# A change to a kernel

A Trainium2 kernel in raw Bass for eight cores. Each change is traced through the code before it is run; then its result is given, and at the end why.

## The inputs

From the reference program:

~~~python
D_MODEL = 1024
BATCH = 4
SEQ = 8192
DEPTH = 1
D_FF = 2816
D_CONV = D_MODEL // 2
D_POOL = D_MODEL - D_CONV
CONV_WIDTH = 31
POOL_WINDOWS = (2, 4, 8, 16)
N_POOL_GROUPS = len(POOL_WINDOWS)
POOL_GROUP = D_POOL // N_POOL_GROUPS
D_IN = 2 * D_CONV + D_POOL
RMS_EPS = 1e-6
LN_EPS = 1e-5
FFN_RES_WEIGHT = 0.5
def setup_inputs(seed: int = 0) -> dict:
    key = jax.random.key(seed)
    ks = jax.random.split(key, 24)
    f32 = jnp.float32
    def nrm(k, shape, fan_in):
        return jax.random.normal(k, shape, f32) * (fan_in ** -0.5)
    def gain(k, n):
        return 1.0 + 0.02 * jax.random.normal(k, (n,), f32)
    def bias(k, n):
        return 0.02 * jax.random.normal(k, (n,), f32)
    return {
        "x": jax.random.normal(ks[0], (BATCH, SEQ, D_MODEL), f32),
        "ffn1_norm": gain(ks[1], D_MODEL),
        "ffn1_w_gate": nrm(ks[2], (D_MODEL, D_FF), D_MODEL),
        "ffn1_w_up": nrm(ks[3], (D_MODEL, D_FF), D_MODEL),
        "ffn1_w_down": nrm(ks[4], (D_FF, D_MODEL), D_FF),
        "mix_norm": gain(ks[5], D_MODEL),
        "w_in": nrm(ks[6], (D_MODEL, D_IN), D_MODEL),
        "conv_dw": nrm(ks[7], (CONV_WIDTH, D_CONV), CONV_WIDTH),
        "conv_dw_b": bias(ks[8], D_CONV),
        "conv_ln_g": gain(ks[9], D_CONV),
        "conv_ln_b": bias(ks[10], D_CONV),
        "conv_pw": nrm(ks[11], (D_CONV, D_CONV), D_CONV),
        "pool_w": nrm(ks[12], (N_POOL_GROUPS, POOL_GROUP, POOL_GROUP), POOL_GROUP),
        "pool_scale": gain(ks[13], D_POOL),
        "w_out": nrm(ks[14], (D_CONV + D_POOL, D_MODEL), D_CONV + D_POOL),
        "ffn2_norm": gain(ks[15], D_MODEL),
        "ffn2_w_gate": nrm(ks[16], (D_MODEL, D_FF), D_MODEL),
        "ffn2_w_up": nrm(ks[17], (D_MODEL, D_FF), D_MODEL),
        "ffn2_w_down": nrm(ks[18], (D_FF, D_MODEL), D_FF),
        "final_norm": gain(ks[19], D_MODEL),
    }
~~~

## The kernel

This version passes the check below. Parts that the changes do not touch are left out, as marked.

~~~python
import numpy as np
import concourse.bass as bass
import concourse.mybir as mybir
from concourse.bass_utils import run_bass_kernel_spmd
F32 = mybir.dt.float32
BF16 = mybir.dt.bfloat16
AF = mybir.ActivationFunctionType
ALU = mybir.AluOpType
D_MODEL = 1024
D_FF = 2816
D_CONV = 512
CONV_W = 31
KC = 8
FCH = 11
CC = 4
HALO = 32
SUBW = 512
TT = 1024
NSLOT = 6
NBANK = 8
NTMP = 3
NSQ = 3
NX = 3
NFIRST = 4
RMS_EPS = 1e-6
LN_EPS = 1e-5
PH = 4
TP = SUBW // PH
HT = HALO // PH
GR = 16
LAG = 9
CG = LAG * 128
V_FFN1, V_MIX, V_FFN2, V_FIN = 0, 8, 16, 24
V_NORM = (V_FFN1, V_MIX, V_FFN2, V_FIN)
V_CB, V_LNG, V_LNB, V_PSC = 32, 48, 64, 80
NV = 84
A, B, H = 0, 1, 2
SUB_N = (SUBW, SUBW, HALO)
GROUPS = ((0, 4), (4, 4), (8, 3))
class Once:
    def __init__(self, eng):
        self.eng, self.got = eng, {}
    def wait_ge(self, s, v):
        if self.got.get(s.name, 0) < v:
            self.got[s.name] = v
            self.eng.wait_ge(s, v)
def schedule(nt):
    out = []
    def sq(j, n, s, c0, c1):
        for c in range(c0, c1):
            out.append(("sq", j, n, s, c))
    def ffn(j, f, subs, hooks):
        if f == 0 and j == 0:
            blocks = GROUPS
        else:
            blocks = ((0, 8), (8, 3))
        def up(s, fc):
            out.append(("up", j, f, s, fc))
            behind(("up", s, fc))
        def behind(key):
            for st in hooks.get(key, ()):
                if st[0] == "sq":
                    sq(*st[1:])
                else:
                    out.append(st)
        for c0, nf in blocks:
            for s in subs:
                for fc in range(c0, c0 + nf):
                    up(s, fc)
        for dg in range(2):
            for s in subs:
                for dl in range(4):
                    out.append(("down", j, f, s, 0, dg * 4 + dl))
        for g0, nf in GROUPS:
            for s in subs:
                for fi in range(nf):
                    up(s, FCH + g0 + fi)
        for s in subs:
            for dc in range(KC):
                out.append(("down", j, f, s, 1, dc))
                if dc > 0:
                    sq(j, 1 if f == 0 else 3, s, dc - 1, dc)
                behind(("down", s, dc))
            sq(j, 1 if f == 0 else 3, s, KC - 1, KC)
    for j in range(nt):
        subs = (A, B, H) if j == 0 else (A, B)
        hooks = {("down", B, 0): [("norm", j, 1, A)], ("down", B, 1): [("h", j, 1, A)]}
        if j == 0:
            for s in subs:
                out.append(("load", 0, s))
            sq(0, 0, A, 0, KC)
            out.append(("norm", 0, 0, A))
            out.append(("h", 0, 0, A))
            hooks[("up", A, 3)] = [("sq", 0, 0, B, 0, KC), ("norm", 0, 0, B), ("h", 0, 0, B)]
            hooks[("up", B, 0)] = [("sq", 0, 0, H, 0, KC)]
            hooks[("up", B, 2)] = [("norm", 0, 0, H)]
            hooks[("up", B, 3)] = [("h", 0, 0, H)]
            hooks[("down", H, 0)] = [("norm", 0, 1, B)]
            hooks[("down", H, 1)] = [("h", 0, 1, B)]
        else:
            hooks[("up", A, 0)] = [("norm", j - 1, 3, B)]
            hooks[("up", A, 1)] = [("out", j - 1, B)]
            hooks[("up", A, 4)] = [("sq", j, 0, B, 0, 4)]
            hooks[("up", A, 5)] = [("sq", j, 0, B, 4, KC)]
            hooks[("up", A, 6)] = [("norm", j, 0, B), ("h", j, 0, B)]
        ffn(j, 0, subs, hooks)
        def ag(s, c):
            out.append(("ag", j, s, c))
        def p(s, c):
            out.append(("p", j, s, c))
        last = H if j == 0 else B
        ag(A, 0)
        ag(A, 1)
        out.append(("rl", j, A, 0))
# ... lines 115 to 169 left out
            out.append(("wq", j, A, dc))
        for dc in range(KC):
            out.append(("wo", j, A, dc))
            if dc in (1, 2):
                out.append(("st", j, B, dc - 1))
            if dc > 0:
                sq(j, 2, A, dc - 1, dc)
        sq(j, 2, A, KC - 1, KC)
        out.append(("conv", j, B, 2))
        out.append(("conv", j, B, 3))
        out.append(("norm", j, 2, A))
        out.append(("evac", j, B, 2))
        out.append(("evac", j, B, 3))
        out.append(("h", j, 2, A))
        wo_b = [("wq", j, B, dc) for dc in range(4)]
        for dc in range(KC):
            wo_b.append(("wo", j, B, dc))
            if dc > 0:
                wo_b.append(("sq", j, 2, B, dc - 1, dc))
        wo_b.append(("sq", j, 2, B, KC - 1, KC))
        if j + 1 < nt:
            wo_b.append(("load", j + 1, A))
        hooks = {("up", A, 1): [("st", j, B, 2), ("st", j, B, 3), ("lna", j, B)],
                 ("up", A, 2): [("lnq", j, B, 0), ("yw", j, B, 0)],
                 ("up", A, 3): [("lnq", j, B, 1), ("yw", j, B, 1), ("yr", j, B, 0)],
                 ("up", A, 4): [("lnq", j, B, 2), ("yw", j, B, 2), ("yr", j, B, 1), ("lnq", j, B, 3), ("yw", j, B, 3),
                                ("yr", j, B, 2), ("yr", j, B, 3)],
                 ("up", A, 5): wo_b,
                 ("up", A, 6): [("norm", j, 2, B), ("h", j, 2, B)],
                 ("down", B, 0): [("norm", j, 3, A)], ("down", B, 1): [("out", j, A)]}
        if j + 1 < nt:
            for c in range(KC):
                hooks[("up", A if c < 4 else B, FCH + c % 4)] = [("sq", j + 1, 0, A, c, c + 1)]
            hooks[("up", A, FCH + 5)] = [("norm", j + 1, 0, A)]
            hooks[("up", A, 2 * FCH - 1)] = [("h", j + 1, 0, A)]
# ... lines 205 to 209 left out
def bank_table(steps):
    tab = {}
    turns = [0] * NBANK
    held = set()
    at = 0
    def give(lab, hold=False):
        nonlocal at
        while at in held:
            at = (at + 1) % NBANK
        tab[lab] = (at, turns[at])
        turns[at] += 1
        if hold:
            held.add(at)
        at = (at + 1) % NBANK
    for st in steps:
        kind = st[0]
# ... lines 226 to 228 left out
        elif kind == "ag":
            give(("a",) + st[1:])
            give(("g",) + st[1:])
        elif kind == "conv":
            give(st, hold=True)
        elif kind == "evac":
            held.discard(tab[("conv",) + st[1:]][0])
        elif kind == "st" and st[3] == 0:
            give(st[:3], hold=True)
        elif kind == "lna":
            held.discard(tab[("st",) + st[1:]][0])
        elif kind == "wq":
            give(("wo",) + st[1:], hold=True)
        elif kind == "wo":
            if st in tab:
                held.discard(tab[st][0])
            else:
                give(st)
        elif kind in ("norm", "down", "p", "fold"):
            give(st)
# ... lines 249 to 280 left out
def build_program(nt=4):
    TOK = nt * TT
    nc = bass.Bass("TRN2", target_bir_lowering=False)
    def din(name, shape):
        return nc.dram_tensor(name, list(shape), F32, kind="ExternalInput").ap()
# ... lines 286 to 290 left out
    W = {}
# ... lines 292 to 299 left out
    outT_d = nc.dram_tensor("outT", [D_MODEL, TOK], F32, kind="ExternalOutput").ap()
    wkeep_d = {}
    for key, name, _, nk, _, ncols, _ in weight_order(1):
        if name is not None and key[0] not in ("pw", "wr"):
            wkeep_d[key[:1] + key[2:]] = nc.dram_tensor("keep_" + "_".join(str(i) for i in key[:1] + key[2:]),
                                                        [128, nk * ncols], BF16, kind="Internal").ap()
    u_d = [nc.dram_tensor(f"u_move{s}", [CC, 128, HALO if s == H else SUBW], BF16, kind="Internal").ap() for s in range(3)]
    y_d = [nc.dram_tensor(f"y_move{s}", [CC, 128, CC * TP], BF16, kind="Internal").ap() for s in range(2)]
    wfold_d = nc.dram_tensor("wfold", [2, 128, 8 * 512], BF16, kind="Internal").ap()
# ... lines 309 to 317 left out
    tmpf = [sb(f"tmpf{i}", [128, SUBW], F32) for i in range(NTMP)]
# ... lines 319 to 323 left out
    bones = sb("bones_sb", [128, 128], BF16)
# ... lines 325 to 329 left out
    bank = [nc.alloc_psum_tensor(f"bank{i}", [128, SUBW], F32) for i in range(NBANK)]
    act = [actT[:, s * FCH * SUBW:(s + 1) * FCH * SUBW].rearrange("p (k c) -> p k c", k=FCH) for s in range(2)]
    PW = 4 + 2 * TP
# ... lines 333 to 344 left out
    def spare(j):
        flat = xbuf[(2 * j + 2) % NX][:].rearrange("p k c -> p (k c)").bitcast(BF16)
        n = CC * SUBW
        v = [flat[:, i * n:(i + 1) * n].rearrange("p (k c) -> p k c", k=CC) for i in range(4)]
        return v[0:2], [i.rearrange("p f (k t) -> p f k t", k=CC) for i in v[2:4]]
    def mixed_of(j, s):
        return spare(j)[0][s]
    def y_of(j, s):
        return spare(j)[1][s]
# ... lines 354 to 363 left out
    bank_full = [sem(f"bank_full{i}") for i in range(NBANK)]
# ... lines 365 to 367 left out
    x_in = [[sem(f"x_in{i}_{c}") for c in range(KC)] for i in range(NX)]
# ... lines 369 to 371 left out
    const_ready = sem("const_ready")
# ... lines 373 to 382 left out
    csq_done = sem("csq_done")
    st_used = sem("st_used")
# ... lines 385 to 389 left out
    tree = sem("tree")
    mixed_done = sem("mixed_done")
    hist_done = sem("hist_done")
    w_kept = [sem(f"w_kept{i}") for i in range(NSLOT)]
    wf_out = [sem(f"wf_out{i}") for i in range(2)]
    steps = schedule(nt)
    BANK = bank_table(steps)
    worder = weight_order(nt)
    WN = {w[0]: n for n, w in enumerate(worder)}
    W_COUNT = []
# ... lines 400 to 404 left out
    WQ = {st for st in steps if st[0] == "wq"}
    KEPT = {}
# ... lines 407 to 412 left out
    NORM = {st[1:]: i for i, st in enumerate(norms)}
    TMP = {}
    for st in steps:
        if st[0] in ("up", "ag", "evac"):
            TMP[st] = len(TMP)
    tmp_labels = list(TMP)
    HN = {st[1:]: i for i, st in enumerate(st for st in steps if st[0] == "h")}
    FIN = {st[1:]: i for i, st in enumerate(st for st in steps if st[0] == "out")}
    def half_no(j, s):
        return 2 * j + s
    def sq_sums(i, c):
        return 7 * i + max(c, 1)
    def full_of(lab):
        b, u = BANK[lab]
        return bank_full[b], u + 1
    def free_of(lab):
        b, u = BANK[lab]
        return bank_free[b], u + 1
    def tmp_free(k):
        lab = tmp_labels[k - NTMP]
        if lab[0] == "up":
            return free_of(("upm",) + lab[1:])
        if lab[0] == "ag":
            return free_of(("a",) + lab[1:])
        _, j, s, c = lab
        if c < CC - 1:
            return st_used, (CC - 1) * half_no(j, s) + c + 1
        return full_of(("st", j, s))
    def x_of(j, s):
        return xhalo if s == H else xbuf[(2 * j + s) % NX]
    def h_of(s):
        return hhalo if s == H else hbuf[s]
    def act_of(s):
        return acthalo if s == H else act[s]
    def x_done(j, n, s, c):
        if n == 0:
            if s == H:
                return xh_in, 16
            return x_in[(2 * j + s) % NX][c], 16 * ((2 * j + s) // NX + 1)
        if n == 1:
            return free_of(("down", j, 0, s, 1, c))
        if n == 2:
            return free_of(("wo", j, s, c))
        return free_of(("down", j, 1, s, 1, c))
    def pe_program(t):
        need = Once(t)
        def open_bank(lab):
            b, u = BANK[lab]
            if u:
                need.wait_ge(bank_free[b], u)
            return bank[b], bank_full[b]
        def weights(key, fi=NFIRST - 1):
            n = WN[key]
            if n < 2:
                need.wait_ge(w_first[n][fi], 16)
            else:
                need.wait_ge(w_full[n % NSLOT], 16 * W_COUNT[n])
            return wring[n % NSLOT]
        need.wait_ge(const_ready, 1)
        for st in steps:
            kind, j = st[0], st[1]
            if kind == "norm":
                n, i = SUB_N[st[3]], NORM[st[1:]]
                ps, full = open_bank(st)
                need.wait_ge(nsq_added, sq_sums(i, KC - 1))
                t.matmul(ps[:, 0:n], lhsT=ones[:], rhs=sqb[:, 0:n], start=True, stop=True).then_inc(full, 1)
            elif kind == "up":
                _, _, f, s, fc = st
# ... lines 481 to 483 left out
                if f == 1 and fc < 2:
                    if fc == 0:
                        wg, wu = weights(("g", j, f, 0, 0)), weights(("u", j, f, 0, 0))
                        out = [(nm, i) for i in range(2) for nm in ("gate", "upm")]
                        opened = [open_bank((nm, j, f, s, i)) for nm, i in out]
                        for k in range(KC):
                            need.wait_ge(h_done, KC * HN[(j, 2, s)] + k + 1)
                            for (nm, i), (ps, full) in zip(out, opened):
                                w = wg if nm == "gate" else wu
                                ins = t.matmul(ps[:, 0:n], lhsT=w[:, k, i * 128:(i + 1) * 128], rhs=h_of(s)[:, k, :],
                                               start=(k == 0), stop=(k == KC - 1))
                                if k == KC - 1:
                                    ins.then_inc(full, 1)
                    continue
                for nm, key in (("gate", "g"), ("upm", "u")):
                    w = weights((key, j, f, half, g), fi)
                    ps, full = open_bank((nm,) + st[1:])
                    for k in range(KC):
                        need.wait_ge(h_done, KC * HN[(j, 2 * f, s)] + k + 1)
                        ins = t.matmul(ps[:, 0:n], lhsT=w[:, k, fi * 128:(fi + 1) * 128], rhs=h_of(s)[:, k, :],
                                       start=(k == 0), stop=(k == KC - 1))
                    ins.then_inc(full, 1)
            elif kind == "down":
                _, _, f, s, half, dc = st
# ... lines 508 to 511 left out
                ps, full = open_bank(st)
                need.wait_ge(*free_of(("upm", j, f, s, half * FCH + FCH - 1)))
                for fl in range(FCH):
                    w = w0 if fl < 8 else w1
                    ins = t.matmul(ps[:, 0:n], lhsT=w[:, fl % 8, dl * 128:(dl + 1) * 128], rhs=act_of(s)[:, fl, :],
                                   start=(fl == 0), stop=(fl == FCH - 1))
                ins.then_inc(full, 1)
            elif kind == "ag":
                _, _, s, c = st
                n = SUB_N[s]
                for nm, key in (("a", "wa"), ("g", "wg")):
                    w = weights((key, j))
                    ps, full = open_bank((nm,) + st[1:])
                    for k in range(KC):
                        need.wait_ge(h_done, KC * HN[(j, 1, s)] + k + 1)
                        ins = t.matmul(ps[:, 0:n], lhsT=w[:, k, c * 128:(c + 1) * 128], rhs=h_of(s)[:, k, :],
                                       start=(k == 0), stop=(k == KC - 1))
                    ins.then_inc(full, 1)
            elif kind == "p":
                _, _, s, c = st
# ... lines 532 to 534 left out
                for k in range(KC):
                    ins = t.matmul(ps[:, 0:n], lhsT=w[:, k, c * 128:(c + 1) * 128], rhs=h_of(s)[:, k, :],
                                   start=(k == 0), stop=(k == KC - 1))
                ins.then_inc(full, 1)
            elif kind == "fold":
                _, _, half, k8 = st
# ... lines 541 to 547 left out
                else:
                    need.wait_ge(const_ready, 9)
                    ins = t.matmul(ps[:], lhsT=pls[:, k8 - CC, :], rhs=wr[:, k8, :], start=True, stop=True)
                ins.then_inc(full, 1)
            elif kind == "conv":
                _, _, s, c = st
# ... lines 554 to 560 left out
                for q in range(CC):
                    g = CC * c + q
                    for d in range(LAG):
                        g0 = HT + s * TP - d
                        ins = t.matmul(ps[:, q * TP:(q + 1) * TP], lhsT=cw[:, g, d * 128:(d + 1) * 128],
                                       rhs=gbuf[:, g, g0:g0 + TP], start=(d == 0), stop=(d == LAG - 1))
                ins.then_inc(full, 1)
            elif kind == "st":
                _, _, s, c = st
                if c == 0:
                    need.wait_ge(const_ready, 5)
                    open_bank(("st", j, s))
                ps = bank[BANK[("st", j, s)][0]]
                full = bank_full[BANK[("st", j, s)][0]]
                k = TMP[("evac", j, s, c)]
                both = tmpf[k % NTMP][:].bitcast(BF16)
                need.wait_ge(csq_done, CC * half_no(j, s) + c + 1)
                for q in range(CC):
                    ins = t.matmul(ps[:, 0:2 * TP], lhsT=bones[:], rhs=both[:, q * 2 * TP:(q + 1) * 2 * TP],
                                   start=(c == 0 and q == 0), stop=(c == CC - 1 and q == CC - 1))
                if c < CC - 1:
                    ins.then_inc(st_used, 1)
                else:
                    ins.then_inc(full, 1)
            elif kind in ("wq", "wo"):
                _, _, s, dc = st
                lab = ("wo",) + st[1:]
                if j == 0:
                    for k in range(2 * CC):
                        need.wait_ge(*free_of(("fold", 0, dc // 4, k)))
                    w = wring[WN[("wo", 0, dc // 4)] % NSLOT]
                else:
                    w = weights(("wo", j, dc // 4))
                cols = slice(dc % 4 * 128, dc % 4 * 128 + 128)
                if kind == "wq" or ("wq",) + st[1:] not in WQ:
                    ps, full = open_bank(lab)
                    need.wait_ge(mixed_done, CC * half_no(j, s) + CC)
                    for g in range(CC):
                        t.matmul(ps[:], lhsT=w[:, CC + g, cols], rhs=mixed_of(j, s)[:, g, :], start=(g == 0), stop=False)
                if kind == "wo":
                    ps, full = bank[BANK[lab][0]], bank_full[BANK[lab][0]]
                    need.wait_ge(y_in[s], 64 * (j + 1))
                    for k in range(CC):
                        ins = t.matmul(ps[:], lhsT=w[:, k, cols], rhs=y_of(j, s)[:, :, k, :], start=False, stop=(k == CC - 1))
                    ins.then_inc(full, 1)
    def act_program(a):
        need = Once(a)
        need.wait_ge(const_ready, 3)
        need.wait_ge(c_vecs, 16)
        for st in steps:
            kind, j = st[0], st[1]
            if kind == "sq":
# ... lines 613 to 615 left out
                if nn == 2 and s == A and c == 4:
                    a.activation(out=scrap[:], in_=epsc[:, 0:1], func=AF.Ln)
                need.wait_ge(*x_done(j, nn, s, c))
                if q >= NSQ:
                    need.wait_ge(nsq_added, sq_sums(*divmod(q - NSQ, KC)))
                a.activation(out=sqf[q % NSQ][:, 0:n], in_=x_of(j, s)[:, c, :], func=AF.Square).then_inc(nsq_done, 1)
            elif kind == "norm":
                n, i = SUB_N[st[3]], NORM[st[1:]]
                need.wait_ge(*full_of(st))
                if i >= 2:
                    old = norms[i - 2][1:]
# ... lines 627 to 636 left out
            elif kind == "up":
                n, k = SUB_N[st[3]], TMP[st]
                lab = ("gate",) + st[1:]
                b = BANK[lab][0]
                need.wait_ge(*full_of(lab))
                if k >= NTMP:
                    need.wait_ge(*tmp_free(k))
                a.activation(out=tmpf[k % NTMP][:, 0:n], in_=bank[b][:, 0:n], func=AF.Silu).then_inc(bank_free[b], 1)
            elif kind == "ag":
                n, k = SUB_N[st[2]], TMP[st]
                lab = ("g",) + st[1:]
                b = BANK[lab][0]
                need.wait_ge(*full_of(lab))
                need.wait_ge(*tmp_free(k))
                a.activation(out=tmpf[k % NTMP][:, 0:n], in_=bank[b][:, 0:n], func=AF.Tanh,
                             scale=0.5).then_inc(bank_free[b], 1)
            elif kind == "p":
                _, _, s, c = st
                b = BANK[st][0]
                need.wait_ge(*full_of(st))
                if s == H:
                    a.activation(out=pbuf[:, PH * c:PH * c + PH, 0:4],
# ... lines 659 to 661 left out
                    c0 = 4 + s * TP
                    a.activation(out=pbuf[:, PH * c:PH * c + PH, c0:c0 + TP],
                                 in_=bank[b][:].rearrange("p (s t) -> p s t", s=PH),
                                 func=AF.Identity).then_inc(bank_free[b], 1)
            elif kind == "fold" and st[3] < CC:
                _, _, half, k8 = st
                b = BANK[st][0]
                n = WN[("wo", 0, half)]
                need.wait_ge(*full_of(worder[n - NSLOT][6]))
                need.wait_ge(*full_of(st))
                a.activation(out=wring[n % NSLOT][:, k8, :], in_=bank[b][:], func=AF.Copy).then_inc(bank_free[b], 1)
            elif kind == "evac":
                _, _, s, c = st
                lab = ("conv",) + st[1:]
                k = TMP[st]
                need.wait_ge(*free_of(lab))
                need.wait_ge(*tmp_free(k))
                both = tmpf[k % NTMP][:].bitcast(BF16).rearrange("p (q two t) -> p q two t", q=CC, two=2)
                src = convo[s][:, CC * c:CC * c + CC, :]
                a.activation(out=both[:, :, 0, :], in_=src, func=AF.Copy)
                a.activation(out=both[:, :, 1, :], in_=src, func=AF.Square).then_inc(csq_done, 1)
            elif kind == "lna":
                s = st[2]
# ... lines 685 to 690 left out
            elif kind == "lnq":
# ... lines 692 to 694 left out
                for i in range(2):
                    need.wait_ge(u_out[s][i], 32 * (j + 1))
                need.wait_ge(ln_mul, CC * half_no(j, s) + q + 1)
                for c in range(CC):
                    g = CC * c + q
                    ins = a.activation(out=ypk[s][:, q, c, :], in_=convo[s][:, g, :], func=AF.Silu,
                                       scale=vecs[:, V_LNG + g:V_LNG + g + 1], bias=vecs[:, V_LNB + g:V_LNB + g + 1])
                ins.then_inc(y_done, 1)
    def dve_program(v):
        need = Once(v)
        v.memset(ones[:], 1.0).then_inc(const_ready, 1)
        v.memset(epsc[:, 0:1], RMS_EPS).then_inc(const_ready, 1)
        v.memset(epsc[:, 1:2], LN_EPS).then_inc(const_ready, 1)
        v.memset(bones[:], 0.0).then_inc(const_ready, 1)
        need.wait_ge(const_ready, 4)
        for s in range(PH):
            ins = v.memset(bones[32 * s:32 * s + 32, 32 * s:32 * s + 32], 1.0)
        ins.then_inc(const_ready, 1)
        need.wait_ge(c_vecs, 16)
        def constants():
            need.wait_ge(c_mask, 16)
            v.tensor_scalar(out=mask, in0=mask, scalar1=0.5, scalar2=None, op0=ALU.mult).then_inc(const_ready, 1)
            need.wait_ge(c_pos, 16)
            for g in range(CC):
                ins = v.tensor_scalar(out=rcnt[:, g, :], in0=posb[:], scalar1=1.0, scalar2=float(2 ** (g + 1)),
                                      op0=ALU.add, op1=ALU.min)
            ins.then_inc(const_ready, 1)
            need.wait_ge(const_ready, 7)
            v.reciprocal(out=rcnt[:], in_=rcnt[:]).then_inc(const_ready, 1)
            need.wait_ge(c_pl, 16)
            for g in range(CC):
                ins = v.tensor_scalar(out=pls[:, g, :], in0=plf[:, g * 128:(g + 1) * 128],
                                      scalar1=vecs[:, V_PSC + g:V_PSC + g + 1], scalar2=None, op0=ALU.mult)
            ins.then_inc(const_ready, 1)
        def quadrant(s, q):
            return convo[s].rearrange("p (k q) t -> p k q t", q=CC)[:, :, q, :]
        def centre(s, q):
            z = quadrant(s, q)
            v.tensor_tensor(out=z, in0=z, in1=lnM.unsqueeze(1).to_broadcast([128, CC, TP]),
                            op=ALU.subtract).then_inc(ln_sub, 1)
        def scale(j, s, q):
            e = half_no(j, s)
            z = quadrant(s, q)
            need.wait_ge(lnr_done, 2 * e + 2)
            need.wait_ge(ln_sub, CC * e + q + 1)
            v.tensor_tensor(out=z, in0=z, in1=lnV.unsqueeze(1).to_broadcast([128, CC, TP]),
                            op=ALU.mult).then_inc(ln_mul, 1)
        for st in steps:
            kind, j = st[0], st[1]
            if kind == "sq":
# ... lines 745 to 751 left out
                if c == KC - 1 and i >= 1:
                    need.wait_ge(*full_of(norms[i - 1]))
                v.tensor_tensor(out=(sqb if c == KC - 1 else sqsum)[:, 0:n],
                                in0=(sqf[KC * i % NSQ] if c == 1 else sqsum)[:, 0:n],
                                in1=sqf[(KC * i + c) % NSQ][:, 0:n], op=ALU.add).then_inc(nsq_added, 1)
            elif kind == "h":
# ... lines 758 to 760 left out
                if nn == 0 and j > 0:
                    need.wait_ge(*full_of(("upm", j - 1, 1, s, 2 * FCH - 1)))
                elif nn == 1:
                    need.wait_ge(*full_of(("upm", j, 0, s, 2 * FCH - 1)))
                for c in range(KC):
                    need.wait_ge(*x_done(j, nn, s, c))
                    col = V_NORM[nn] + c
                    v.scalar_tensor_tensor(out=h_of(s)[:, c, :], in0=x_of(j, s)[:, c, :], scalar=vecs[:, col:col + 1],
                                           in1=stt[i % 2][:, 0:n], op0=ALU.mult, op1=ALU.mult).then_inc(h_done, 1)
                if (j, nn, s) == (0, 0, A):
                    constants()
            elif kind == "up":
                _, _, f, s, fc = st
                n, k = SUB_N[s], TMP[st]
                half, fl = divmod(fc, FCH)
                lab = ("upm",) + st[1:]
                b = BANK[lab][0]
                need.wait_ge(*full_of(lab))
                need.wait_ge(*free_of(("gate",) + st[1:]))
                if half == 1:
                    need.wait_ge(*full_of(("down", j, f, s, 0, KC - 1)))
                elif f == 1:
                    g = min((fl + 1) * SUBW // 2 // PW // PH, CC - 1) if s == A else CC - 1
                    if j + 1 < nt:
                        need.wait_ge(hist_done, 5 * j + g + 1)
                    else:
                        need.wait_ge(mixed_done, CC * half_no(j, B) + g + 1)
                elif f == 0 and j > 0:
                    need.wait_ge(*full_of(("down", j - 1, 1, s, 1, KC - 1)))
                v.tensor_tensor(out=act_of(s)[:, fl, :], in0=bank[b][:, 0:n], in1=tmpf[k % NTMP][:, 0:n],
                                op=ALU.mult).then_inc(bank_free[b], 1)
            elif kind == "down":
                _, _, f, s, half, dc = st
                n = SUB_N[s]
                b = BANK[st][0]
                need.wait_ge(*full_of(st))
                if half == 1:
                    need.wait_ge(*free_of(("down", j, f, s, 0, dc)))
# ... lines 799 to 803 left out
            elif kind == "ag":
                _, _, s, c = st
                n, k = SUB_N[s], TMP[st]
                b = BANK[("a",) + st[1:]][0]
                need.wait_ge(*full_of(("a",) + st[1:]))
                need.wait_ge(*free_of(("g",) + st[1:]))
                if s != H and j > 0:
                    need.wait_ge(y_in[s], 64 * j)
                to = uhalo if s == H else uch[s]
                v.scalar_tensor_tensor(out=to[:, c, :], in0=tmpf[k % NTMP][:, 0:n], scalar=1.0,
                                       in1=bank[b][:, 0:n], op0=ALU.add, op1=ALU.mult).then_inc(bank_free[b], 1)
            elif kind == "evac":
                _, _, s, c = st
                lab = ("conv",) + st[1:]
                b = BANK[lab][0]
                need.wait_ge(*full_of(lab))
                bias = vecs[:, V_CB + CC * c:V_CB + CC * c + CC].unsqueeze(2).to_broadcast([128, CC, TP])
                v.tensor_tensor(out=convo[s][:, CC * c:CC * c + CC, :], in0=bank[b][:].rearrange("p (q t) -> p q t", q=CC),
                                in1=bias, op=ALU.add).then_inc(bank_free[b], 1)
            elif kind == "fold" and st[3] >= CC:
                _, _, half, k8 = st
                b = BANK[st][0]
                n = WN[("wo", 0, half)]
                need.wait_ge(*full_of(worder[n - NSLOT][6]))
                need.wait_ge(*full_of(st))
                v.tensor_copy(out=wring[n % NSLOT][:, k8, :], in_=bank[b][:]).then_inc(bank_free[b], 1)
            elif kind == "lna":
                s = st[2]
                e = half_no(j, s)
                b = BANK[("st", j, s)][0]
                need.wait_ge(*full_of(("st", j, s)))
                if e > 0:
                    need.wait_ge(ln_mul, CC * e)
                v.tensor_scalar(out=lnM, in0=bank[b][:, 0:TP], scalar1=1.0 / D_CONV, scalar2=None,
# ... lines 838 to 841 left out
                v.scalar_tensor_tensor(out=lnV, in0=bank[b][:, TP:2 * TP], scalar=1.0 / D_CONV, in1=lnV, op0=ALU.mult,
                                       op1=ALU.subtract).then_inc(bank_free[b], 1)
                need.wait_ge(csq_done, CC * e + CC)
                centre(s, 0)
                centre(s, 1)
# ... lines 847 to 851 left out
            elif kind == "wo":
                _, _, s, dc = st
                xs = x_of(j, s)[:, dc, :]
                b = BANK[st][0]
                need.wait_ge(*full_of(st))
                need.wait_ge(*free_of(("down", j, 0, s, 1, dc)))
                v.tensor_tensor(out=xs, in0=bank[b][:], in1=xs, op=ALU.add).then_inc(bank_free[b], 1)
            elif kind == "out":
                s = st[2]
# ... lines 861 to 867 left out
    def pool_program(p):
        need = Once(p)
        w_n = [0]
        n_tree = [0]
        def load_weights(upto):
            while w_n[0] < min(upto, len(worder)):
                n = w_n[0]
                w_n[0] += 1
                _, name, r0, nk, c0, ncols, _ = worder[n]
                if name is None:
                    continue
                if n >= NSLOT:
                    need.wait_ge(*full_of(worder[n - NSLOT][6]))
                    if worder[n - NSLOT][1] is None:
                        need.wait_ge(wf_out[worder[n - NSLOT][0][2]], 16)
                    if n - NSLOT in KEPT:
                        need.wait_ge(w_kept[n % NSLOT], 16 * KEPT[n - NSLOT])
                if name == "wfold":
                    need.wait_ge(wf_out[r0], 16)
                    src = wfold_d[r0].rearrange("p (k c) -> p k c", k=8)
                elif worder[n][0][1] > 0:
                    key = worder[n][0]
                    first = WN[key[:1] + (0,) + key[2:]]
                    need.wait_ge(w_kept[first % NSLOT], 16 * KEPT[first])
                    src = wkeep_d[key[:1] + key[2:]].rearrange("p (k c) -> p k c", k=nk)
                else:
                    src = W[name][r0:r0 + nk * 128, c0:c0 + ncols].rearrange("(k p) c -> p k c", p=128)
                p.dma_start(out=wring[n % NSLOT][:, 0:nk, 0:ncols], in_=src).then_inc(w_full[n % NSLOT], 16)
        def first_weights(piece):
            cols = slice(piece * 128, (piece + 1) * 128)
            for n, name in enumerate(("ffn1_g", "ffn1_u")):
                src = W[name][:, cols].rearrange("(k p) c -> p k c", p=128)
                p.dma_start(out=wring[n][:, :, cols], in_=src).then_inc(w_first[n][piece], 16)
        def level(out, a, b):
            need.wait_ge(tree, n_tree[0])
            p.tensor_tensor(out=out, in0=a, in1=b, op=ALU.add).then_inc(tree, 1)
            n_tree[0] += 1
        first_weights(0)
        for c in range(KC):
            need.wait_ge(x_in[1][c], 16)
        for piece in range(1, NFIRST):
            first_weights(piece)
        w_n[0] = 2
        load_weights(NSLOT)
        def tap_tile(g):
            p.tensor_tensor(out=cw[:, g, :].rearrange("p (e c) -> p e c", c=32),
                            in0=mask.unsqueeze(1).to_broadcast([128, LAG * PH, 32]),
                            in1=taps[:, g * LAG * PH:(g + 1) * LAG * PH].unsqueeze(2).to_broadcast([128, LAG * PH, 32]),
                            op=ALU.mult).then_inc(cw_done, 1)
        need.wait_ge(c_taps, 16)
        need.wait_ge(const_ready, 6)
        n_tap = [0]
        for st in steps:
            kind, j = st[0], st[1]
            if kind == "up" and j == 0 and st[2] == 0 and st[3] != H and st[4] >= 4 and n_tap[0] < GR:
# ... lines 923 to 925 left out
                    load_weights(10)
                if st[3:] == (A, 11):
                    load_weights(12)
                need.wait_ge(*full_of(("upm",) + st[1:]))
                tap_tile(n_tap[0])
                n_tap[0] += 1
            elif kind == "tree":
                s = st[2]
                if s == A:
                    load_weights(WN[("wr", 0, 1)] + 1 if j == 0 else WN[("g", j, 1, 0, 0)] + 1)
                    for c in range(CC):
                        need.wait_ge(*free_of(("p", j, H if j == 0 else A, c)))
                    if j > 0:
                        p.tensor_copy(out=pbuf[:, :, 0:4], in_=phist[:]).then_inc(tree, 1)
                        n_tree[0] += 1
                        i, turn = (2 * j - 1) % NX, (2 * j - 1) // NX
                        for c in range(KC):
                            need.wait_ge(x_out[i][c], 16 * (turn + 1))
                    else:
                        need.wait_ge(const_ready, 8)
                else:
                    load_weights(WN[("g", 0, 1, 0, 0)] + 1 if j == 0 else WN[("u", j, 1, 0, 1)] + 1)
                    for c in range(CC):
                        need.wait_ge(*free_of(("p", j, B, c)))
                L = 4 + TP
                for g in range(CC):
                    x = pbuf[:, PH * g:PH * g + PH, s * TP:s * TP + L]
                    s1, s2 = psc
                    if CC * half_no(j, s) + g > 0:
                        need.wait_ge(mixed_done, CC * half_no(j, s) + g)
                    level(s1[:, 1:4, :], x[:, 1:4, :], x[:, 0:3, :])
                    level(s1[:, 0:1, 1:L], x[:, 0:1, 1:L], x[:, 3:4, 0:L - 1])
# ... lines 958 to 969 left out
                    mean = s2 if src is s1 else s1
                    need.wait_ge(tree, n_tree[0])
                    p.tensor_scalar(out=mean[:, :, 4:L], in0=src[:, :, 4:L], scalar1=1.0 / 2 ** (g + 1), scalar2=None,
                                    op0=ALU.mult).then_inc(tree, 1)
                    n_tree[0] += 1
                    if j == 0 and s == A:
                        need.wait_ge(tree, n_tree[0])
                        p.tensor_tensor(out=mean[:, :, 4:8], in0=src[:, :, 4:8],
                                        in1=rcnt[:, g, :].rearrange("p (s t) -> p s t", s=PH), op=ALU.mult).then_inc(tree, 1)
                        n_tree[0] += 1
                    need.wait_ge(tree, n_tree[0])
                    mx = mixed_of(j, s)[:, g, :].rearrange("p (s t) -> p s t", s=PH)
                    p.tensor_tensor(out=mx, in0=mean[:, :, 4:L], in1=x[:, :, 4:L], op=ALU.subtract).then_inc(mixed_done, 1)
                    if s == B and j + 1 < nt:
                        p.tensor_copy(out=phist[:, PH * g:PH * g + PH, :],
                                      in_=pbuf[:, PH * g:PH * g + PH, 2 * TP:2 * TP + 4]).then_inc(hist_done, 1)
                    if j == 0 and s == B and g == 1:
                        load_weights(WN[("u", 0, 1, 0, 1)] + 1)
                if s == B:
                    if j + 1 < nt:
                        need.wait_ge(*full_of(("conv", j, A, CC - 1)))
                        for i in range(2):
                            need.wait_ge(g_in[B][i], 64 * (j + 1))
                        p.tensor_copy(out=gbuf[:, :, 0:HT], in_=gbuf[:, :, 2 * TP:2 * TP + HT]).then_inc(hist_done, 1)
        load_weights(len(worder))
    def sp_program(e):
        need = Once(e)
        e.dma_start(out=vecs[:], in_=vecs_d).then_inc(c_vecs, 16)
        def keep(key):
            n = WN[key]
            _, _, _, nk, _, ncols, _ = worder[n]
            if n < 2:
                for q in range(NFIRST):
                    need.wait_ge(w_first[n][q], 16)
            else:
                need.wait_ge(w_full[n % NSLOT], 16 * W_COUNT[n])
            e.dma_start(out=wkeep_d[key[:1] + key[2:]].rearrange("p (k c) -> p k c", k=nk),
                        in_=wring[n % NSLOT][:, 0:nk, 0:ncols]).then_inc(w_kept[n % NSLOT], 16)
        for st in steps:
            kind, j = st[0], st[1]
            if j == 0 and kind == "up" and st[3] == A and st[4] % FCH % 4 == 0:
                keep(("g", 0, st[2], st[4] // FCH, st[4] % FCH // 4))
                keep(("u", 0, st[2], st[4] // FCH, st[4] % FCH // 4))
            if j == 0 and kind == "down" and st[3] == A and st[5] % 4 == 0:
                keep(("d", 0, st[2], st[4], st[5] // 4, 0))
                keep(("d", 0, st[2], st[4], st[5] // 4, 1))
            if j == 0 and kind == "ag" and st[2:] == (A, 0):
                keep(("wa", 0))
                keep(("wg", 0))
            if j == 0 and kind == "p" and st[2:] == (A, 0):
                keep(("wp", 0))
            if kind == "load":
                s = st[2]
                i, turn = (2 * j + s) % NX, (2 * j + s) // NX
                if s == H:
                    e.dma_start(out=xhalo, in_=xT_d[:, 0:HALO].rearrange("(k p) c -> p k c", p=128)).then_inc(xh_in, 16)
                    e.dma_start(out=plf, in_=plT_d).then_inc(c_pl, 16)
                    continue
                if j == 0 and s == B:
                    e.dma_start(out=mask, in_=mask_d).then_inc(c_mask, 16)
                    e.dma_start(out=posb[:], in_=pos_d).then_inc(c_pos, 16)
                if j > 0 and s == A:
                    need.wait_ge(*full_of(("wo", j - 1, B, KC - 1)))
                d0 = HALO + j * TT + s * SUBW
                for c in range(KC):
                    if turn > 0:
                        need.wait_ge(x_out[i][c], 16 * turn)
                    e.dma_start(out=xbuf[i][:, c, :],
                                in_=xT_d[c * 128:(c + 1) * 128, d0:d0 + SUBW]).then_inc(x_in[i][c], 16)
                if j == 0 and s == B:
                    e.dma_start(out=taps, in_=taps_d).then_inc(c_taps, 16)
            elif kind == "rl":
# ... lines 1042 to 1049 left out
                else:
# ... lines 1051 to 1055 left out
                    if j > 0:
                        need.wait_ge(*full_of(("conv", j - 1, B, CC - 1)))
                        need.wait_ge(hist_done, 5 * j)
                    need.wait_ge(u_out[s][i], 32 * (j + 1))
# ... lines 1060 to 1103 left out
_CACHE = {}
def _pack_vecs(ffn1_norm, mix_norm, ffn2_norm, final_norm, conv_dw_b, conv_ln_g, conv_ln_b, pool_scale):
    v = np.zeros((128, NV), np.float32)
    def put(col, a):
        a = np.asarray(a, np.float32)
        k = a.shape[0] // 128
        v[:, col:col + k] = a.reshape(k, 128).T
    def put_groups(col, a):
        a = np.asarray(a, np.float32).reshape(GR, 32).T
        v[:, col:col + GR] = np.tile(a, (PH, 1))
# ... lines 1114 to 1122 left out
def _pack_taps(conv_dw):
    w = np.asarray(conv_dw, np.float32).reshape(CONV_W, GR, 32)
    t = np.zeros((PH, 32, GR, LAG, PH), np.float32)
    for r in range(PH):
        for d in range(LAG):
            for s in range(PH):
                i = CONV_W - 1 - PH * d - s + r
                if 0 <= i < CONV_W:
                    t[r, :, :, d, s] = w[i].T
    return t.reshape(128, GR * LAG * PH)
def kernel(x, ffn1_norm, ffn1_w_gate, ffn1_w_up, ffn1_w_down, mix_norm, w_in,
# ... lines 1134 to 1139 left out
    TOK = T // per_b
# ... lines 1141 to 1146 left out
    shared = {
        "vecs": _pack_vecs(ffn1_norm, mix_norm, ffn2_norm, final_norm, conv_dw_b, conv_ln_g, conv_ln_b, pool_scale),
        "taps": _pack_taps(conv_dw),
        "mask": np.tile(np.eye(32, dtype=np.float32), (PH, 1)),
# ... lines 1151 to 1180 left out
~~~

## The check

Each version is built for the chip and then run in the instruction-level simulator with its race detector on. The run must end, and the outputs must be finite and agree with the reference within bounds. A version can fail by a data race, a semaphore race, a deadlock, NaN or inf, wrong values, a read of memory that it has not written, or a refusal by the build. The simulator fills memory that was never written with NaN and refuses most reads of bytes that still belong to an earlier tile. The race detector takes semaphore waits and drains, with what follows from them, as order. Queue order serves between TensorE's matmuls and transposes, except in the row-tile case below; on another engine it does not order a compute instruction's write after an earlier compute instruction's read, whatever the distance. It also counts as data races, when nothing orders them, two engines on one PSUM bank and 32-partition quadrant, reads included; two matmuls from different row tiles of one tiling mode into one bank and quadrant; and two Pool instructions in which different Q7 cores both read or both write the same 16 partitions, the cores being counted from each operand's start partition. A wait on an engine's compute instruction covers its earlier compute instructions. Most reads of SBUF or PSUM bytes last written under another tensor's name are refused, padding included.

## Change 1, to the kernel above

~~~diff
--- before.py
+++ after.py
@@ -91,18 +91,17 @@
             sq(0, 0, A, 0, KC)
             out.append(("norm", 0, 0, A))
             out.append(("h", 0, 0, A))
-            hooks[("up", A, 3)] = [("sq", 0, 0, B, 0, KC), ("norm", 0, 0, B), ("h", 0, 0, B)]
-            hooks[("up", B, 0)] = [("sq", 0, 0, H, 0, KC)]
-            hooks[("up", B, 2)] = [("norm", 0, 0, H)]
-            hooks[("up", B, 3)] = [("h", 0, 0, H)]
+            hooks[("up", A, 0)] = [("sq", 0, 0, B, 0, KC), ("norm", 0, 0, B), ("h", 0, 0, B)]
+            hooks[("up", A, 2)] = [("sq", 0, 0, H, 0, KC)]
+            hooks[("up", A, 3)] = [("norm", 0, 0, H), ("h", 0, 0, H)]
             hooks[("down", H, 0)] = [("norm", 0, 1, B)]
             hooks[("down", H, 1)] = [("h", 0, 1, B)]
         else:
             hooks[("up", A, 0)] = [("norm", j - 1, 3, B)]
             hooks[("up", A, 1)] = [("out", j - 1, B)]
-            hooks[("up", A, 4)] = [("sq", j, 0, B, 0, 4)]
-            hooks[("up", A, 5)] = [("sq", j, 0, B, 4, KC)]
-            hooks[("up", A, 6)] = [("norm", j, 0, B), ("h", j, 0, B)]
+            hooks[("up", A, 3)] = [("sq", j, 0, B, 0, 4)]
+            hooks[("up", A, 4)] = [("sq", j, 0, B, 4, KC)]
+            hooks[("up", A, 5)] = [("norm", j, 0, B), ("h", j, 0, B)]
         ffn(j, 0, subs, hooks)
         def ag(s, c):
             out.append(("ag", j, s, c))
@@ -176,11 +175,14 @@
                 sq(j, 2, A, dc - 1, dc)
         sq(j, 2, A, KC - 1, KC)
         out.append(("conv", j, B, 2))
+        out.append(("norm", j, 2, A))
         out.append(("conv", j, B, 3))
-        out.append(("norm", j, 2, A))
         out.append(("evac", j, B, 2))
+        out.append(("h", j, 2, A))
         out.append(("evac", j, B, 3))
-        out.append(("h", j, 2, A))
+        out.append(("st", j, B, 2))
+        out.append(("st", j, B, 3))
+        out.append(("lna", j, B))
         wo_b = [("wq", j, B, dc) for dc in range(4)]
         for dc in range(KC):
             wo_b.append(("wo", j, B, dc))
@@ -189,10 +191,9 @@
         wo_b.append(("sq", j, 2, B, KC - 1, KC))
         if j + 1 < nt:
             wo_b.append(("load", j + 1, A))
-        hooks = {("up", A, 1): [("st", j, B, 2), ("st", j, B, 3), ("lna", j, B)],
-                 ("up", A, 2): [("lnq", j, B, 0), ("yw", j, B, 0)],
-                 ("up", A, 3): [("lnq", j, B, 1), ("yw", j, B, 1), ("yr", j, B, 0)],
-                 ("up", A, 4): [("lnq", j, B, 2), ("yw", j, B, 2), ("yr", j, B, 1), ("lnq", j, B, 3), ("yw", j, B, 3),
+        hooks = {("up", A, 1): [("lnq", j, B, 0), ("yw", j, B, 0)],
+                 ("up", A, 2): [("lnq", j, B, 1), ("yw", j, B, 1), ("yr", j, B, 0)],
+                 ("up", A, 3): [("lnq", j, B, 2), ("yw", j, B, 2), ("yr", j, B, 1), ("lnq", j, B, 3), ("yw", j, B, 3),
                                 ("yr", j, B, 2), ("yr", j, B, 3)],
                  ("up", A, 5): wo_b,
                  ("up", A, 6): [("norm", j, 2, B), ("h", j, 2, B)],
@@ -468,6 +469,22 @@
             else:
                 need.wait_ge(w_full[n % NSLOT], 16 * W_COUNT[n])
             return wring[n % NSLOT]
+        def statistics(j, s, c):
+            if c == 0:
+                need.wait_ge(const_ready, 5)
+                open_bank(("st", j, s))
+            ps = bank[BANK[("st", j, s)][0]]
+            full = bank_full[BANK[("st", j, s)][0]]
+            k = TMP[("evac", j, s, c)]
+            both = tmpf[k % NTMP][:].bitcast(BF16)
+            need.wait_ge(csq_done, CC * half_no(j, s) + c + 1)
+            for q in range(CC):
+                ins = t.matmul(ps[:, 0:2 * TP], lhsT=bones[:], rhs=both[:, q * 2 * TP:(q + 1) * 2 * TP],
+                               start=(c == 0 and q == 0), stop=(c == CC - 1 and q == CC - 1))
+            if c < CC - 1:
+                ins.then_inc(st_used, 1)
+            else:
+                ins.then_inc(full, 1)
         need.wait_ge(const_ready, 1)
         for st in steps:
             kind, j = st[0], st[1]
@@ -494,6 +511,9 @@
                                                start=(k == 0), stop=(k == KC - 1))
                                 if k == KC - 1:
                                     ins.then_inc(full, 1)
+                        if s == A:
+                            statistics(j, B, 2)
+                            statistics(j, B, 3)
                     continue
                 for nm, key in (("gate", "g"), ("upm", "u")):
                     w = weights((key, j, f, half, g), fi)
@@ -567,21 +587,8 @@
                 ins.then_inc(full, 1)
             elif kind == "st":
                 _, _, s, c = st
-                if c == 0:
-                    need.wait_ge(const_ready, 5)
-                    open_bank(("st", j, s))
-                ps = bank[BANK[("st", j, s)][0]]
-                full = bank_full[BANK[("st", j, s)][0]]
-                k = TMP[("evac", j, s, c)]
-                both = tmpf[k % NTMP][:].bitcast(BF16)
-                need.wait_ge(csq_done, CC * half_no(j, s) + c + 1)
-                for q in range(CC):
-                    ins = t.matmul(ps[:, 0:2 * TP], lhsT=bones[:], rhs=both[:, q * 2 * TP:(q + 1) * 2 * TP],
-                                   start=(c == 0 and q == 0), stop=(c == CC - 1 and q == CC - 1))
-                if c < CC - 1:
-                    ins.then_inc(st_used, 1)
-                else:
-                    ins.then_inc(full, 1)
+                if s == A or c < 2:
+                    statistics(j, s, c)
             elif kind in ("wq", "wo"):
                 _, _, s, dc = st
                 lab = ("wo",) + st[1:]
@@ -668,6 +675,7 @@
                 b = BANK[st][0]
                 n = WN[("wo", 0, half)]
                 need.wait_ge(*full_of(worder[n - NSLOT][6]))
+                need.wait_ge(w_kept[n % NSLOT], 16 * KEPT[n - NSLOT])
                 need.wait_ge(*full_of(st))
                 a.activation(out=wring[n % NSLOT][:, k8, :], in_=bank[b][:], func=AF.Copy).then_inc(bank_free[b], 1)
             elif kind == "evac":
@@ -767,7 +775,7 @@
                     col = V_NORM[nn] + c
                     v.scalar_tensor_tensor(out=h_of(s)[:, c, :], in0=x_of(j, s)[:, c, :], scalar=vecs[:, col:col + 1],
                                            in1=stt[i % 2][:, 0:n], op0=ALU.mult, op1=ALU.mult).then_inc(h_done, 1)
-                if (j, nn, s) == (0, 0, A):
+                if (j, nn, s) == (0, 0, H):
                     constants()
             elif kind == "up":
                 _, _, f, s, fc = st
@@ -825,6 +833,7 @@
                 b = BANK[st][0]
                 n = WN[("wo", 0, half)]
                 need.wait_ge(*full_of(worder[n - NSLOT][6]))
+                need.wait_ge(w_kept[n % NSLOT], 16 * KEPT[n - NSLOT])
                 need.wait_ge(*full_of(st))
                 v.tensor_copy(out=wring[n % NSLOT][:, k8, :], in_=bank[b][:]).then_inc(bank_free[b], 1)
             elif kind == "lna":
@@ -902,6 +911,8 @@
             need.wait_ge(tree, n_tree[0])
             p.tensor_tensor(out=out, in0=a, in1=b, op=ALU.add).then_inc(tree, 1)
             n_tree[0] += 1
+        for c in range(CC):
+            need.wait_ge(x_in[0][c], 16)
         first_weights(0)
         for c in range(KC):
             need.wait_ge(x_in[1][c], 16)
@@ -932,7 +943,7 @@
             elif kind == "tree":
                 s = st[2]
                 if s == A:
-                    load_weights(WN[("wr", 0, 1)] + 1 if j == 0 else WN[("g", j, 1, 0, 0)] + 1)
+                    load_weights(WN[("wp", 0)] + 1 if j == 0 else WN[("g", j, 1, 0, 0)] + 1)
                     for c in range(CC):
                         need.wait_ge(*free_of(("p", j, H if j == 0 else A, c)))
                     if j > 0:
@@ -944,7 +955,7 @@
                     else:
                         need.wait_ge(const_ready, 8)
                 else:
-                    load_weights(WN[("g", 0, 1, 0, 0)] + 1 if j == 0 else WN[("u", j, 1, 0, 1)] + 1)
+                    load_weights(WN[("g", j, 1, 0, 0)] + 1)
                     for c in range(CC):
                         need.wait_ge(*free_of(("p", j, B, c)))
                 L = 4 + TP
@@ -983,8 +994,10 @@
                     if s == B and j + 1 < nt:
                         p.tensor_copy(out=phist[:, PH * g:PH * g + PH, :],
                                       in_=pbuf[:, PH * g:PH * g + PH, 2 * TP:2 * TP + 4]).then_inc(hist_done, 1)
-                    if j == 0 and s == B and g == 1:
-                        load_weights(WN[("u", 0, 1, 0, 1)] + 1)
+                    if j == 0 and s == A and g == 1:
+                        load_weights(WN[("wr", 0, 1)] + 1)
+                    if s == B and g == 1:
+                        load_weights(WN[("u", j, 1, 0, 1)] + 1)
                 if s == B:
                     if j + 1 < nt:
                         need.wait_ge(*full_of(("conv", j, A, CC - 1)))
@@ -1008,15 +1021,16 @@
         for st in steps:
             kind, j = st[0], st[1]
             if j == 0 and kind == "up" and st[3] == A and st[4] % FCH % 4 == 0:
+                if st[2] == 0 and st[4] < 8:
+                    need.wait_ge(*full_of(("upm", 0, 0, A, st[4] + 4)))
                 keep(("g", 0, st[2], st[4] // FCH, st[4] % FCH // 4))
                 keep(("u", 0, st[2], st[4] // FCH, st[4] % FCH // 4))
             if j == 0 and kind == "down" and st[3] == A and st[5] % 4 == 0:
                 keep(("d", 0, st[2], st[4], st[5] // 4, 0))
                 keep(("d", 0, st[2], st[4], st[5] // 4, 1))
-            if j == 0 and kind == "ag" and st[2:] == (A, 0):
+            if j == 0 and kind == "tree" and st[2] == A:
                 keep(("wa", 0))
                 keep(("wg", 0))
-            if j == 0 and kind == "p" and st[2:] == (A, 0):
                 keep(("wp", 0))
             if kind == "load":
                 s = st[2]
~~~

### Trace

1. The diff, in order.
- `schedule`, j = 0: the sq, norm and h of B and H move to hooks behind up A 0, 2 and 3. Touches `sqf`, `sqb`, `stt`, `hbuf[1]`, `hhalo` and the bank order.
- `schedule`, j > 0: the B sq, norm and h move one up-step earlier.
- `schedule`, mixer end: `norm j,2,A` moves between conv B 2 and B 3, h moves between the evacs, and st B 2, st B 3 and lna B move in front of the FFN2 ups. This alters bank holds.
- FFN2 hooks: lnq/yw/yr move one hook earlier.
- `pe_program`: the st body becomes `statistics`. For B, c = 2 and 3 are emitted inside up A 0 of FFN2, after its four matmul groups.
- fold on ACT and DVE: an added `w_kept` wait.
- DVE: `constants()` moves from after h A to after h H.
- Pool: a wait on `x_in[0][0..3]`, and weight loads split or moved in the trees.
- SP: a wait on `upm` before the early keeps, and the keeps of wa/wg/wp move to tree A.

2. j = 0 norm order. The norms stay A, B, H, so NORM indices and sq counts keep their order. On PE: up A 0, norm B, up A 1 to 3, norm H. ACT runs the Silu of up A 0 and then sq B, which waits `x_in[1][c]`. SP issues all loads at the start. Single `sqb` is protected by `need.wait_ge(*full_of(norms[i - 1]))`. `stt` for norm H (i = 2) is guarded in part by left-out lines under `if i >= 2`. up B 0 follows h B and up H 0 follows h H, with `h_done` waits. No cycle.

3. `constants()` later. Does Pool wait for `const_ready` 6 while PE needs Pool? Pool issues `first_weights(0..3)` and `load_weights(NSLOT)` before that wait, so up A 0 to 3 and norm H can run, then DVE reaches `constants()`. The masks, positions and `plf` are loaded by SP up front. Where the views `mask` and `plf` live is left out, so nothing is concluded from overlap.

4. j > 0 hooks. sq B needs x of (j, B). The printed j > 0 hooks hold no load, so it sits in earlier, left-out lines. h B waits `full_of(("upm", j - 1, 1, s, 2 * FCH - 1))`, already issued on PE. This closes.

5. Mixer end: what does PE do and when? New step order: conv B 2, norm, conv B 3, evac 2, h, evac 3, st 2, st 3, lna, then up A 0, 1. On PE, st B 2 and 3 are skipped by `if s == A or c < 2`. They run in up A 0 after all of `opened = [open_bank((nm, j, f, s, i)) for nm, i in out]`, which waits on four banks: gate 0, upm 0, gate 1, upm 1. The statistics therefore follow those four waits in PE's queue.

6. Can one of these four banks be the statistics bank? `bank_table` runs in step order, and
`elif kind == "lna": held.discard(tab[("st",) + st[1:]][0])`
now happens before up A 0, so the hold no longer protects the bank during up A 0. The position of `at` decides. Let S be the bank given at `("st", j, B, 0)`, behind wo A 1. After it, `at` = S + 1 modulo 8.

7. Count the gives after S. wo A entries that have a wq take no new bank (`if st in tab: held.discard`). The loop around `out.append(("wq", j, A, dc))` has its header left out. The B half uses `range(4)`, and the wo code (`("wq",) + st[1:] not in WQ`) expects part of the eight to lack a wq. With four:
- wo A 2, 3: discards only.
- wo A 4, 5, 6, 7: S+1, S+2, S+3, S+4.
- conv B 2: S+5 (held); norm: S+6; conv B 3: S+7 (held).
That is seven gives, so `at` = S + 8 = S. The printed steps between contain no other give: sq, evac and h take none, and st 2 and 3 fail `st[3] == 0`. The wq holds on dc 2 and 3 are released before wo A 4, so no skip intervenes.

8. Before the change, S was still held at up A 0 and 1, so `while at in held` skipped it. Now lna has discarded S, and up A 0 starts from `at` = S: gate 0 is S, upm 0 S+1, gate 1 S+2, upm 1 S+3. (The give lines for up are left out, but `BANK` labels gate and upm per step.) If the wq count were 5, 6 or 7, S would still be among the four, as the second, third or fourth. With 2 or 3, eight or nine gives wrap past held S and the four banks avoid it.

9. Follow the wait. With gate 0 on S, `open_bank` does `need.wait_ge(bank_free[b], u)` where u counts the statistics turn. That turn's increment is the end of DVE's lna:
`v.scalar_tensor_tensor(out=lnV, in0=bank[b][:, TP:2 * TP], ...).then_inc(bank_free[b], 1)`,
behind `need.wait_ge(*full_of(("st", j, s)))`. That full is incremented only by `statistics(j, B, 3)` (`ins.then_inc(full, 1)`), which stands on PE after the blocked `open_bank`. PE waits for DVE and DVE for PE. Nothing else raises `bank_free[S]` to u. It is met already at j = 0 if the wq loop covers j = 0.

10. Otherwise, do temporaries hold? evac B 3 takes the slot of evac B 0, whose `st_used` comes from st B 0, run earlier. up A 0's Silu waits evac slots through `st_used` or the st full, both posted by the deferred statistics, which need only `csq_done`. No second cycle.

11. fold waits. `KEPT[n - NSLOT]` must exist; KEPT and `weight_order` are left out. The added wait matches the later keeps of wa/wg, so the fold cannot overwrite a slot still being copied out. Two keeps of one slot are separated by Pool's `w_kept` wait before reload, or, in a slot that the fold fills, by the fold's `w_kept` wait.

12. Pool. wp is loaded before waiting on the p banks; wr comes at g = 1 of tree A. Whether a fold stands before p H on PE is left out. The load of u(j,1,0,1) at g = 1 of tree B reuses the slot six entries back. If wo 0, wo 1, g, u, g, u is the order, that is the entry before wo 0, not a weight waiting for mixed B. It closes under that order, which is itself unseen.

13. SP. At up A 0 it waits upm A 4, which uses weights n = 2, 3; at up A 4 it waits upm A 8, using n = 4, 5. `load_weights(NSLOT)` has issued all of these without any keep, and the x loads come earlier in SP's queue. No cycle.

14. Weighing. The strongest fault is steps 7 to 9: the hold on the statistics bank ends in the table before PE has produced the statistics, and the rotation lands on that bank with four wq steps. The one unseen fact is the A-half wq range; four, as in the B half, gives a certain hang at the first FFN2 up A 0, on every schedule. No printed line suggests an earlier race or wrong value. Forecast: deadlock.

Verdict before the run: it deadlocks (chance of passing: 27 in 100).

### Result

The version deadlocked.

~~~text
DeadlockException: Deadlock detected!
simulate(): machine quiescent with 5 timeline(s) still parked — deadlock:
  Core 0: PE waits for ACT, ACT waits for DVE, DVE waits for PE.
  Core 0: PE is stuck at I-2691 (EventSemaphore, just after kernel.py:585): bank_free1 (Sem109) is 31 and must be >= 32. ACT I-14045 (Activation, kernel.py:651) would add 1, but comes 6 instructions after I-14039, where ACT is stuck; 129 more instructions would add to it.
  Core 0: ACT is stuck at I-14039 (EventSemaphore, just before kernel.py:696): bank_free1 (Sem109) is 31 and must be >= 32. DVE I-16785 (TensorScalarPtr, kernel.py:851) would add 1, but comes 6 instructions after I-16779, where DVE is stuck; 129 more instructions would add to it.
  Core 0: DVE is stuck at I-16779 (EventSemaphore, just before kernel.py:846): bank_full1 (Sem101) is 31 and must be >= 32. PE I-2731 (Matmult, kernel.py:510) would add 1, but comes 40 instructions after I-2691, where PE is stuck; 129 more instructions would add to it.
  Core 0: SP is stuck at I-20662 (EventSemaphore, just before kernel.py:1083): y_done (Sem219) is 4 and must be >= 5. ACT I-14056 (Activation, kernel.py:708) would add 1, but comes 17 instructions after I-14039, where ACT is stuck; 27 more instructions would add to it.
  Core 0: PL is stuck at I-19832 (EventSemaphore, just before kernel.py:904): bank_full0 (Sem100) is 33 and must be >= 35. PE I-2780 (Matmult, kernel.py:523) would add 1, but comes 89 instructions after I-2691, where PE is stuck; 127 more instructions would add to it.
~~~

## Trying a fix

Steps 6 to 9 found this fault. PE waits for bank_free1 >= 32 before the FFN2 up groups, and DVE in lna waits for bank_full1 >= 32, with 31 in both. A repair must hold bank 1 in the table until up A 1 has its banks, as PE opens all four before statistics(j, B, 2).

~~~diff
--- before.py
+++ after.py
@@ -225,4 +225,6 @@
     for st in steps:
         kind = st[0]
+        if kind == "up" and st[2:] == (1, A, 2):
+            held.discard(tab[("st", st[1], B)][0])
         if kind == "up":
             give(("gate",) + st[1:])
@@ -238,5 +240,6 @@
             give(st[:3], hold=True)
         elif kind == "lna":
-            held.discard(tab[("st",) + st[1:]][0])
+            if st[2] == A:
+                held.discard(tab[("st",) + st[1:]][0])
         elif kind == "wq":
             give(("wo",) + st[1:], hold=True)
~~~

The first four FFN2 banks now skip the statistics bank and land on the banks of wo A 4 to 7, which DVE frees without the statistics. PE then reaches the deferred matmuls, and lna on DVE and ACT can end. Half A releases as before. The hold adds no bank beyond what the passing kernel held. Left-out storage for mask and plf, read later by constants(), could still hide a race, but a pass is the likelier outcome. Chance of passing: 82 in 100.

The patched version passed the check.

The run confirms that the table fix breaks the cycle of PE, ACT and DVE; the patched version was not run on a chip. It cures the fault: the early `lna` and deferred statistics stay, and only the statistics bank's early reuse is given up. "A repair must hold bank 1" is too strong: calling `statistics` before `opened` also breaks the cycle, but loses the deferral. "The banks of wo A 4 to 7" guesses at A's left-out `wq` range.

## Why change 1 failed

A static bank table must not give a bank's next turn to anything that the engine opens before the instructions that fill the bank for its present turn. A hold that lasts until then ensures this; without one it depends on where the rotation lands. The rule comes from `open_bank`, which waits for the previous turn's release, and from PE's order inside up A 0, where `opened` stands before `statistics(j, B, 2)`. Before the change, `lna` for B stood behind up A 1, so `while at in held` kept the statistics bank out of all four banks, and PE had issued the statistics before anything could ask for its next turn.

On a chip (not run) the same waits stand in the engines' own streams, and the Trainium skill's page on debugging hangs names an unsatisfiable set of semaphore waits as a cause of kernel hangs. The chip would hang too.

The trace in hindsight. Steps 6 to 9 decided it. Step 7's seven gives recount correctly if four `wq` steps precede A's `wo`, but that loop header is left out, as the step said; the give lines for `up` in step 8 are left out too. The message shows that the statistics bank is among the four, and that it is a gate's, since ACT's I-14045 is a Silu that would free it; gate 0 is likely, only six instructions after ACT's wait, but ACT's `lna` lines are left out.

Step 9 is false in a detail: `bank_full` is one semaphore per bank, so the full that `lna` waits for is not raised only by `statistics(j, B, 3)`; the `up` matmul at line 510 would raise it first. In the same way the Silu at I-14045 would add to `bank_free1`, so `lna` is not the only source of that count. The cycle holds all the same: both matmuls stand behind I-2691, and the Silu stands behind ACT's wait for `lna`. Nor is the `lnV` write the end of `lna`: two `centre` calls follow it. Step 9's "already at j = 0" is borne out: `y_done` is 4 and SP needs 5, and each `lnq` adds one, so only A's half of j = 0 is through. Step 10 names the wrong step: with three slots, up A 0 takes the slot of the entry before evac B 2, so it is up A 1 and up A 2 that wait for the deferred statistics. Steps 11 and 12 rested on unseen `KEPT` and weight order; the patched version, which passed, keeps those waits and loads, so in the simulator they are all met.

To carry over. When a producer is emitted later in an engine's stream than its step in the schedule, check that no bank opened before the producer is the one that it fills: either the static hold lasts past them all, or the rotation, counted up to there, does not reach that bank.
